# A change to a kernel

A Trainium2 kernel in raw Bass. Each change is traced through the code before it is run; then its result is given, and at the end why.

## The inputs

From the reference program:

~~~python
D_MODEL = 1024
BATCH = 1
SEQ = 256
DEPTH = 2
A_HEADS = 4
A_HEAD_DIM = 128
D_A = A_HEADS * A_HEAD_DIM
CHUNK = 128
B_GROUPS = 4
D_B = D_MODEL - D_A
B_CONV = 3
D_IN_AB = 2 * D_A + 3 * D_B
D_RNN = D_MODEL
LRU_HEADS = 8
LRU_HEAD_DIM = D_RNN // LRU_HEADS
C_CONV = 4
LRU_C = 8.0
N_GROUPS = 4
EXPERTS_PER_GROUP = 8
N_EXPERTS = N_GROUPS * EXPERTS_PER_GROUP
TOP_K = 2
D_EXPERT = 512
MOE_BLOCK = 128
N_EVEN = (DEPTH + 1) // 2
N_ODD = DEPTH // 2
EPS = 1e-6
POOL_WINDOWS = (2, 4, 8, 16)
POOL_GROUPS = len(POOL_WINDOWS)
POOL_GROUP_DIM = D_MODEL // 8
POOL_DIM = POOL_GROUPS * POOL_GROUP_DIM
POOL_WMAX = max(POOL_WINDOWS)
HEAD_DIM = 64
N_Q_HEADS = D_MODEL // 128
N_KV_HEADS = 2
GQA_GROUP = N_Q_HEADS // N_KV_HEADS
ATTN_DIM = N_Q_HEADS * HEAD_DIM
KV_DIM = N_KV_HEADS * HEAD_DIM
WINDOW = 128
BLOCK = 128
ROPE_THETA = 500000.0
ROT_DIM = HEAD_DIM // 4
N_BRANCHES = 2
IN_DIM = POOL_DIM + ATTN_DIM + 2 * KV_DIM + N_BRANCHES * D_MODEL
D_FF = 2816
def setup_inputs(seed=0):
    out = dict(first_inputs(seed))
    for name, value in second_inputs(seed + 1).items():
        if name != "x":
            out[name + "_2"] = value
    return out
def setup_inputs(seed=0):
    import zlib
    import numpy as np
    out = dict(_drawn_inputs(seed))
    spreads = {}
    factors = {'c_b_a': 8.0,
     'c_b_x': 5.849,
     'moe_b_rg': 4.089,
     'q_norm_2': 8.0,
     'k_norm_2': 8.0,
     'sinks_2': 46.118}
    for name, (base, spread) in spreads.items():
        noise = np.random.default_rng([zlib.crc32(name.encode()), seed]).standard_normal(out[name].shape)
        drawn = base * np.exp(spread * noise) if base else spread * noise
        out[name] = __import__('jax').numpy.asarray(drawn.astype(out[name].dtype))
    for name, factor in factors.items():
        out[name] = (out[name] * factor).astype(out[name].dtype)
    return out
~~~

## The kernel

This version passes the check below. Parts that the changes do not touch are left out, as marked.

~~~python
import numpy as np
import concourse.bass as bass
from concourse import mybir
from concourse.alu_op_type import AluOpType as ALU
F32 = mybir.dt.float32
I32 = mybir.dt.int32
BF16 = mybir.dt.bfloat16
F32R = mybir.dt.float32r
ACTF = mybir.ActivationFunctionType
X = mybir.AxisListType.X
P = 128
D = 1024
KD = D // P
T = 256
TT = T // P
# ... lines 16 to 37 left out
CHUNK = 256
RING_F = KD * CHUNK
EXP_F = KD * D_EXP
WORK_F = 8320
SCRATCH_F = 10080
def constant_table():
# ... lines 44 to 46 left out
    parts.append(("before", (i[:, None] < i[None, :]) * 1.0))
# ... lines 48 to 78 left out
def dense_chunks():
# ... lines 80 to 90 left out
    chunks += [(("ab", j), cols("ab_w_in", 0, c * CHUNK), True) for j, c in enumerate((2, 3, 0, 1, 6, 7, 8, 9, 4, 5))]
# ... lines 92 to 99 left out
    for l in range(2):
        for s, w in ((f"f1{l}", "w_ffn1"), (f"m{l}", None), (f"f2{l}", "w_ffn2")):
# ... lines 102 to 106 left out
            chunks += [((s, j), cols("w_in_2", l, c * CHUNK), True) for j, c in enumerate([2, 3, 4, 0, 1] + list(range(5, 13)))]
# ... lines 108 to 112 left out
class Signal:
    def __init__(self, nc, name, known, step=1):
        self.sem, self.step, self.n = nc.alloc_semaphore(name), step, 0
# ... lines 116 to 120 left out
    def value(self, event):
        return self.step if self.known is None else self.known[event]
# ... lines 123 to 125 left out
    def wait_ge(self, signal, *event):
        value = signal.value(event)
        if self.seen.get(signal.name, 0) < value:
            self.seen[signal.name] = value
            self.e.wait_ge(signal.sem, value)
def build(nc, a, out, known):
    G, V, S, TE = nc.gpsimd, nc.vector, nc.scalar, nc.tensor
    PE, ACT, DVE, POOL, SP = (Waiting(e) for e in (nc.tensor, nc.scalar, nc.vector, nc.gpsimd, nc.sync))
    mm = nc.tensor.matmul
    signals = []
    def signal(name, step=1):
# ... lines 137 to 139 left out
    products = signal("products")
    rounded = signal("rounded")
    acted = signal("acted")
    remainder = signal("remainder")
    vec = signal("vec")
    pooled = signal("pooled")
# ... lines 146 to 157 left out
    def place(name, n, dt=F32, at=None):
        if at is None:
            at = top[0]
            top[0] += (4 * n + 63) // 64 * 64
        return nc.alloc_sbuf_tensor_at(name, [P, n], dt, offset=at)[:, :], at
    def k_view(ap, n):
        return ap.rearrange("p (k n) -> p k n", n=n)
    consts, _ = place("consts", n_const)
    small, _ = place("small", n_small)
    xflat, _ = place("xT", KD * T)
    hflat, _ = place("hT", KD * T)
    xT, hT = k_view(xflat, T), k_view(hflat, T)
    work, work_at = place("work", WORK_F)
    rinv, _ = place("rinv", T + 8)
    root_inverse, rinv, of_token = rinv, rinv[:, 0:T], rinv[:, T:T + TT]
    both = [place(n, KD)[0] for n in ("gain_both", "gain_squared")]
    most_tokens, _ = place("most_tokens", 2, I32)
    zeros, _ = place("zeros", 256, F32)
    zeros = nc.alloc_sbuf_tensor_at("zeros16", [P, 512], BF16, offset=_)[:, :]
    probe, _ = place("probe", 1)
    n_route = KD * (N_GROUPS + N_EXP)
    routers, _ = place("routers", 2 * n_route)
    w_route = [k_view(routers[:, l * n_route:(l + 1) * n_route], N_GROUPS + N_EXP) for l in range(2)]
    dense, dense_at = place("dense_ring", RING * RING_F)
    dense_ring = [dense[:, s * RING_F:(s + 1) * RING_F] for s in range(RING)]
    ring3, ring3_at = place("expert_ring_a", 3 * EXP_F)
    lent, lent_at = place("expert_ring_b", 3 * EXP_F)
    assert top[0] <= nc.sbuf_top
    expert_ring = [m[:, s * EXP_F:(s + 1) * EXP_F] for m in (ring3, lent) for s in range(3)]
    extra = [dense[:, s * EXP_F:(s + 1) * EXP_F] for s in range(3)]
    w_halves = [[place(f"w_{h}{i}", RING_F, F32R, lent_at + 4 * (2 * i + j) * RING_F)[0]
                 for j, h in enumerate(("hi", "lo"))] for i in range(2)]
    h_halves = [k_view(place(f"h_{h}", KD * T, F32R, lent_at + 4 * (4 + j) * RING_F)[0], T)
                for j, h in enumerate(("hi", "lo"))]
    hid_halves = [[place(f"hid_{h}{i}", GF * T, F32R, ring3_at + 4 * (2 * i + j) * GF * T)[0]
                   for j, h in enumerate(("hi", "lo"))] for i in range(2)]
    scratch, _ = place("scratch", SCRATCH_F, F32, ring3_at + 16 * GF * T)
    ps = nc.alloc_psum_tensor("ps", [P, 8, 512], F32)
    bank = [ps[:, b, :] for b in range(8)]
    again_done = {(l, tag): (nc.alloc_semaphore(f"pe_{tag}{l}"), nc.alloc_semaphore(f"act_{tag}{l}"),
                             nc.alloc_semaphore(f"dve_{tag}{l}"),
                             [nc.alloc_semaphore(f"matrix{s}_{tag}{l}") for s in range(RING)],
                             nc.alloc_semaphore(f"shift_{tag}{l}"))
                  for l in range(2) for tag in ("more", "rest")}
    turns = nc.alloc_semaphore("turns")
    def C(name):
        return consts[:, cw[name][0]:cw[name][0] + cw[name][1]]
    def small_of(name, at=0, n=None):
        c0, width = sw[name]
        return small[:, c0 + at:c0 + at + (width - at if n is None else n)]
    def view(m, at, n, w=T):
        return m[:, at:at + n * w].rearrange("p (k t) -> p k t", k=n)
    PAD_B = 2
    ab_y, ab_cen = view(work, 0, KD), view(work, 1024, TT, D_A)
# ... lines 212 to 224 left out
    xs = k_view(wk(KD * P), P)
# ... lines 226 to 228 left out
    lg = k_view(wk(TT * (N_GROUPS + N_EXP)), N_GROUPS + N_EXP)
    posm, gates, chosen, tmp_e, one1 = (k_view(wk(TT * N_EXP), N_EXP) for _ in range(5))
    gmx, goh = k_view(wk(TT * 8), 8), k_view(wk(TT * N_GROUPS), N_GROUPS)
    col_of = [gmx[:, :, i:i + 1] for i in range(8)]
    assert at[0] <= WORK_F
    NORM_F = 7168
    square_sum, final_sum = work[:, NORM_F:NORM_F + 2 * T], work[:, NORM_F + 2 * T:NORM_F + 3 * T]
# ... lines 236 to 240 left out
    U, L = N_HEADS, T + EDGE
# ... lines 242 to 246 left out
    qkT = k_view(heads[:, TT * U * HD:], T)
# ... lines 248 to 251 left out
    sig = k_view(wk(16 * T, scratch), T)
# ... lines 253 to 255 left out
    sq = of_tokens(p1)
    prob = [wk(N_Q * P).rearrange("p (h k) -> p h k", h=N_Q), p1.rearrange("p (h k) -> p h k", h=N_Q)]
    poolT, poolY, oT = (k_view(wk(4 * T), T) for _ in range(3))
    v_tok = k_view(wk(TT * P), P)
# ... lines 260 to 262 left out
    y_halves = [k_view(place(f"y_{h}", KD * T, F32R, work_at + 4 * j * KD * T)[0], T) for j, h in enumerate(("hi", "lo"))]
    ms = small_q[:, 0:TT * U].rearrange("p (a u) -> p a u", a=TT)
# ... lines 265 to 269 left out
    place_of = {key: n % RING for n, key in enumerate(order)}
    halved = [key for key, _, split in chunks if split]
    turn = {key: n for n, key in enumerate(halved)}
# ... lines 273 to 276 left out
    def tile_of(ap, key, f):
        if key[1] == "d":
            return ap[:, f * D:(f + 1) * D]
        return k_view(ap, CHUNK)[:, :, f * P:(f + 1) * P]
    def half_of(key, f, j):
        ap = w_halves[turn[key] % 2][j][:, f * D:(f + 1) * D]
        return ap if key[1] == "d" else k_view(ap, P)
    def weights(key):
        return [w.rearrange("p (f j n) -> p f j n", f=2, n=P) for w in w_halves[turn[key] % 2]]
    STAGES = ["ab", "moe0", "lru", "moe1", "f10", "m0", "f20", "f11", "m1", "f21"]
# ... lines 287 to 289 left out
    before = dict(zip(STAGES, ["in"] + STAGES))
# ... lines 291 to 296 left out
    GAIN["f10"] = both[0]
# ... lines 298 to 300 left out
    halves_free = {"ab": None, "lru": None, "f10": None,
                   "m0": (("f10", "u", N_GRP - 1), 1), "f20": (("m0", 12), 1), "f11": (("f20", "u", N_GRP - 1), 1),
                   "m1": (("f11", "u", N_GRP - 1), 1), "f21": (("m1", 12), 1)}
    hT_free = {"lru": (products, "h_tok", "moe0", 3),
               "f10": (products, "h_tok", "moe1", 3)}
    def x_event(s, q):
        p = before[s]
# ... lines 308 to 310 left out
    def over_tiles(row):
        return row.unsqueeze(1).to_broadcast([P, 2, T])
    def seq(ins, *event):
        ins.then_inc(vec.up(*event), 1)
        DVE.e.wait_ge(vec.sem, vec.n)
        DVE.seen[vec.name] = vec.n
    def pool_seq(ins, *event):
        ins.then_inc(pooled.up(*event), 1)
        POOL.e.wait_ge(pooled.sem, pooled.n)
# ... lines 320 to 326 left out
    def places(l):
# ... lines 328 to 335 left out
        last, after = {}, []
        for n, where in enumerate(taken):
            after.append(last.get(where))
            last[where] = n
        return taken, after, last
    PLACES = [places(l) for l in range(2)]
    def matrix_event(l, pr, s):
        ring, i = PLACES[l][0][pr * RING + s]
        at = {"a": 0, "b": 3, "x": 6}[ring] + i
        return (expert_ring + extra)[at], (matrix_loaded + extra_loaded)[at]
    FURTHER = [expert_ring[0:3] + expert_ring[4:6] + [extra[EXTRA[l][1][0] // 2]] for l in range(2)]
    def read_by(l, n):
        pr, s = divmod(n, RING)
        return ("gu", l, pr, s // 2) if s < 4 else ("down", l, pr)
    def last_of(l, *where):
        return read_by(l, PLACES[l][2][where])
    PT_BANK = (0, 1, 4, 5, 6, 7)
    BRANCH_BANK = ((2, 3, 0, 1), (4, 5, 6, 7))
    def pe_program(_):
        emptied = [()] * 8
        def claim(b, *by):
            if emptied[b]:
                PE.wait_ge(*emptied[b])
            emptied[b] = by
        def triple(o, w, x, start, stop, **kw):
            mm(o, w[0], x[0], start=start, stop=False, **kw)
            mm(o, w[0], x[1], start=False, stop=False, **kw)
            return mm(o, w[1], x[0], start=False, stop=stop, **kw)
        def square_mean(s, b):
            claim(b, acted, "rms", s)
            PE.wait_ge(vec if s in ("ab", "lru") else pooled, "ss", s)
            mm(bank[b][:, 0:T], C("mean"), square_sum[:, 0:T], start=True, stop=False)
            ins = mm(bank[b][:, 0:T], C("mean"), square_sum[:, T:2 * T], start=False, stop=True)
            if s in AS_COLUMNS:
                for tt in range(TT):
                    for j in range(2):
                        ins = mm(bank[b][:, T + tt:T + tt + 1], square_sum[:, j * T + tt * P:j * T + (tt + 1) * P],
                                 C("mean")[:, 0:1], start=j == 0, stop=j == 1)
            if s == "f10":
                PE.wait_ge(vec, "final_sum")
                ins = mm(bank[b][:, T:2 * T], C("mean"), final_sum, start=True, stop=True)
            ins.then_inc(products.up("ms", s), 1)
        def tile_products(key, b, ready, x=h_halves, ks=range(KD)):
            w = weights(key)
            for f in range(2):
                PE.wait_ge(remainder, key, f)
                for n, k in enumerate(ks):
                    PE.wait_ge(*ready(k))
                    ins = triple(bank[b][:, f * T:(f + 1) * T], [v[:, f, k, :] for v in w],
                                 [v[:, k, :] for v in x], n == 0, n == KD - 1)
                ins.then_inc(products.up(key, f), 1)
        def token_products(key, b, s):
            w = weights(key)
            PE.wait_ge(remainder, key, 1)
            for tt in range(TT):
                for k in range(KD):
                    PE.wait_ge(remainder, "h", s, k)
                    ins = triple(bank[b][:, tt * CHUNK:(tt + 1) * CHUNK],
                                 [h[:, k, tt * P:(tt + 1) * P] for h in h_halves],
                                 [v[:, :, k, :] for v in w], k == 0, k == KD - 1)
            ins.then_inc(products.up(key, 1), 1)
        def h_of(s):
            return lambda k: (remainder, "h", s, k)
        def project(s, first, ready, ks=range(KD), x=h_halves):
            after = after_of(s)
            for j in range(4):
                claim(1 + j, vec, "x", s, j)
                if (s, first + j) in AS_LOADED:
                    as_loaded((s, first + j), 1 + j, lambda k: (vec, "gy", k // 2), lru_gate)
                else:
# ... lines 406 to 411 left out
        def logits(s, q):
# ... lines 413 to 419 left out
            for k in (2 * q, 2 * q + 1):
                PE.wait_ge(vec, "h", s, k)
                for tt in range(TT):
                    ins = mm(bank[6 + tt][:, 0:n], hT[:, k, tt * P:(tt + 1) * P], w_route[l][:, k, :],
# ... lines 424 to 426 left out
        def sums_of_tokens(s, q):
            if q == 2:
                for tt in range(TT):
                    claim(5 * tt, acted, "rms", s, tt)
                PE.wait_ge(pooled, "ss", s)
            else:
                PE.wait_ge(acted, "sq", s, 3)
            x = k_view(square_sum, T) if q == 2 else pair(squares_of_moe, 3)
            for tt in range(TT):
                for j in range(2):
                    ins = mm(bank[5 * tt][:, 0:1], x[:, j, tt * P:(tt + 1) * P], C("mean")[:, 0:1],
                             start=q == 2 and j == 0, stop=q == 3 and j == 1)
                if q == 3:
                    ins.then_inc(products.up("ms", s, tt), 1)
        def ab():
# ... lines 442 to 447 left out
            for j, b in enumerate((3, 4, 5, 6, 7, 1, 3, 4)):
                claim(b, vec, *out_of[j])
                tile_products(("ab", 2 + j), b, h_of("ab"))
# ... lines 451 to 456 left out
                if j == 6:
# ... lines 458 to 460 left out
                    for h in range(NA):
                        for c in range(TT):
                            ins = mm(bank[h // 2 * 2][:, (h % 2) * T + c * P:(h % 2) * T + (c + 1) * P],
# ... lines 464 to 466 left out
        def lru():
            wa, wx = (k_view(slot(("lru", n))[:, 0:KD * P], P) for n in ("c_w_a", "c_w_x"))
            def gates(g):
                for m in range(2):
                    claim(2 + m, acted, "tanh", g, m)
                    for f in range(2):
                        h = 2 * g + f
                        PE.wait_ge(vec, "xr", h)
                        ins = mm(bank[2 + m][:, f * T:(f + 1) * T], (wa, wx)[m][:, h, :], lru_xr[:, h, :], start=True, stop=True)
                    ins.then_inc(products.up("gate", g, m), 1)
            for j, b in enumerate((0, 1, 2, 0)):
                claim(b, vec, "xr_in", j)
                tile_products(("lru", j), b, h_of("lru"))
# ... lines 480 to 490 left out
                tile_products(("lru", 4 + j), 4 + j, h_of("lru"))
            project("lru", 8, lambda k: (remainder, "gy", k // 2))
        def as_loaded(key, b, ready, x):
            w = k_view(slot(key), CHUNK)
            PE.wait_ge(dense_loaded[place_of[key]], *key)
            for f in range(2):
                for k in range(KD):
                    PE.wait_ge(*ready(k))
                    ins = mm(bank[b][:, f * T:(f + 1) * T], w[:, k, f * P:(f + 1) * P], x[:, k, :], start=k == 0, stop=k == KD - 1)
                ins.then_inc(products.up(key, f), 1)
        def moe(l):
# ... lines 502 to 512 left out
            mm(b7[:, 0:N_EXP], C("before"), chosen[:, 0, :], start=True, stop=True)
            mm(b7[:, N_EXP:2 * N_EXP], C("ones"), chosen[:, 0, :], start=True, stop=False)
            mm(b7[:, N_EXP:2 * N_EXP], C("before"), chosen[:, 1, :], start=False, stop=True)
            mm(b7[:, 2 * N_EXP:3 * N_EXP], C("ones"), chosen[:, 0, :], start=True, stop=False)
            mm(b7[:, 2 * N_EXP:3 * N_EXP], C("ones"), chosen[:, 1, :], start=False, stop=True).then_inc(
# ... lines 518 to 525 left out
        def gather(b):
            for k in range(4 * b, 4 * b + 4):
                for tt in range(TT):
                    ins = mm(bank[b][:, (k % 4) * P:(k % 4 + 1) * P], h_tok[:, tt * D + k * P:tt * D + (k + 1) * P],
                             pick[:, tt * P:(tt + 1) * P], start=tt == 0, stop=tt == TT - 1)
            return ins
        def gate_up(pr, m, matrix, ks=range(KD)):
            half = D_EXP // 2
            for k in ks:
                for x in range(2):
                    w = k_view(matrix[x], D_EXP)
                    for hf in range(2):
                        c = (2 * x + hf) * CAP
                        ins = mm(bank[2 + pr][c:c + CAP, m * half:(m + 1) * half],
# ... lines 540 to 542 left out
        def down_pair(pr, matrix, fs=range(FE)):
            for n in range(2):
                for f in fs:
                    for x in range(2):
                        w = k_view(matrix[x], D)
                        c = (f % 2) * P + x * 2 * CAP + (f // 2) * CAP
                        r0 = (2 * pr + x) * CAP
                        ins = mm(bank[6 + n][r0:r0 + CAP, :], hidT[pr][:, c:c + CAP],
# ... lines 551 to 556 left out
        def combine(b, q):
            for j in range(2):
                ins = mm(bank[b][:, j * T:(j + 1) * T], y_slots[:, (2 * q + j) * P:(2 * q + j + 1) * P], spread,
                         start=True, stop=True)
            return ins
        def quad(l, qd):
# ... lines 563 to 604 left out
            for q, b in enumerate((5, 0, 1, 4)):
# ... lines 606 to 620 left out
        def further(l, tag, passes):
            fp, fa, fv, fm, _ = again_done[l, tag]
            with TE.Fori(0, passes) as p:
                with TE.Fori(0, QUADS) as g:
# ... lines 625 to 642 left out
                    for q, b in enumerate((5, 0, 1, 4)):
# ... lines 644 to 646 left out
        def ffn(s):
# ... lines 648 to 654 left out
            def down(g):
# ... lines 656 to 663 left out
                for n, (f, k) in enumerate(steps):
# ... lines 665 to 673 left out
            for q in range(4):
                claim(4 + q, vec, "x", s, q)
                mm(bank[4 + q], zeros[:, 0:P], zeros[:, :], start=True, stop=False, skip_group_check=True)
# ... lines 677 to 680 left out
        def mix(l):
            s = f"m{l}"
            for j in range(13):
# ... lines 684 to 702 left out
                if j == 8:
# ... lines 704 to 706 left out
                    for i in range(4):
                        for g in range(2):
                            r = slice(g * HD, (g + 1) * HD)
                            mm(bank[2 * g + i // 2][:, (i % 2) * 2 * P:(i % 2 + 1) * 2 * P], qkT[r, i, P:2 * P], qkT[r, 4, :],
                               start=True, stop=True)
                            ins = mm(bank[4 + g][:, i * P:(i + 1) * P], qkT[r, i, 0:P], qkT[r, 4, 0:P],
                                     start=True, stop=True)
                    ins.then_inc(products.up("scores", s), 1)
                if j == 11:
                    PE.wait_ge(dense_loaded[place_of[s, "pool_w"]], s, "pool_w")
                    wp = k_view(slot((s, "pool_w"))[:, 0:4 * P], P)
                    PE.wait_ge(pooled, "pool", s)
                    for b in range(2):
                        claim(b, vec, "poolY", s, 2 * b + 1)
                    for g in range(4):
                        ins = mm(bank[g // 2][:, (g % 2) * T:(g % 2 + 1) * T], wp[:, g, :], poolT[:, g, :], start=True, stop=True)
# ... lines 723 to 743 left out
            for j in range(4):
                for g in range(2):
# ... lines 746 to 748 left out
                    mm(o[:, 0:P], v[0], pT_of(0, h, 0), start=True, stop=True)
                    mm(o[:, P:2 * P], v[0], pT_of(1, h, 0), start=True, stop=False)
                    ins = mm(o[:, P:2 * P], v[1], pT_of(1, h, 1), start=False, stop=True)
# ... lines 752 to 757 left out
        def branch(s, br, i):
# ... lines 759 to 761 left out
            w = k_view(slot((s, name, c)), 512)
            b = BRANCH_BANK[br][i]
            claim(b, vec, "merge", s, br, i)
            for f in range(2):
                for k in range(4):
                    ins = mm(bank[b][:, f * T:(f + 1) * T], w[:, k, (2 * q + f) * P:(2 * q + f + 1) * P],
# ... lines 768 to 784 left out
    def act_program(_):
# ... lines 786 to 791 left out
        def hi(key, halves=(0, 1)):
            ACT.wait_ge(dense_loaded[place_of[key]], *key)
            for f in halves:
                if turn[key] >= 2:
                    ACT.wait_ge(products, *used(halved[turn[key] - 2], f))
                if key[0] in ("lru", "f10"):
                    ACT.wait_ge(products, *last_of(0 if key[0] == "lru" else 1, "b", turn[key] % 2))
                S.copy(half_of(key, f, 0), tile_of(slot(key), key, f)).then_inc(rounded.up(key, f), 1)
        def square_for_tokens(s, q):
# ... lines 801 to 803 left out
            S.activation(pair(squares_of_moe, q), pair(xT, q), ACTF.Square).then_inc(acted.up("sq", s, q), 1)
        def gained(s, q):
# ... lines 806 to 808 left out
            elif s == "f10":
# ... lines 810 to 813 left out
            for k in (2 * q, 2 * q + 1):
                S.activation(h_halves[0][:, k, :], xT[:, k, :], ACTF.Copy, scale=GAIN[s][:, k:k + 1]).then_inc(
                    rounded.up("h", s, k), 1)
        def squares(s):
            if s in hT_free:
                ACT.wait_ge(*hT_free[s])
            elif s != "ab":
                ACT.wait_ge(products, "ms", before[s])
            for q in range(4):
                S.activation(pair(hT, q), pair(xT, q), ACTF.Square).then_inc(acted.up("sq", s, q), 1)
        def rms_later(s, b):
            ACT.wait_ge(products, "ms", s)
            n = T + TT if s in AS_COLUMNS else T
            S.activation(root[:, 0:n], bank[b][:, 0:n], ACTF.Sqrt, bias=C("eps")).then_inc(acted.up("rms", s), 1)
        def ab():
            hi(("ab", 0))
# ... lines 830 to 832 left out
            hi(("ab", 1))
# ... lines 834 to 836 left out
            hi(("ab", 2))
            rms_later("ab", 0)
            hi(("ab", 3))
# ... lines 840 to 847 left out
            for j in range(2):
                hi(("ab", 4 + j))
# ... lines 850 to 859 left out
            hi(("ab", 6))
            ACT.wait_ge(vec, "var")
            S.activation(ab_stat[:, 8:10], ab_stat[:, 8:10], ACTF.Sqrt).then_inc(acted.up("std"), 1)
            for n in (7, 8, 9, 10):
                hi(("ab", n))
            for q in range(4):
                ACT.wait_ge(products, ("ab", 9), 1)
                ACT.wait_ge(vec, *(("yb", q - 2) if q > 1 else ("ya", 2 * q + 1)))
                S.copy(pair(h_halves[0], q), pair(ab_y, q)).then_inc(rounded.up("y", q), 1)
            hi(("ab", 11))
            project("ab", 10, [("ab", 12), ("ab", 13)])
        def project(s, first, ahead):
            after = after_of(s)
            for j in range(4):
                if j:
                    (gained if after in LATER else square_for_tokens)(after, j - 1)
                if j < len(ahead):
                    hi(ahead[j])
# ... lines 878 to 880 left out
        def lru():
            for q in range(4):
                gained("lru", q)
            hi(("lru", 1))
            table(ACTF.Sqrt)
            squares("lru")
            hi(("lru", 2))
            rms_later("lru", 3)
            hi(("lru", 3))
# ... lines 890 to 918 left out
            hi(("lru", 4))
            first_tap(1)
            hi(("lru", 5))
# ... lines 922 to 925 left out
            hi(("lru", 6))
            gates(2)
            gates(3)
            hi(("lru", 7))
# ... lines 930 to 935 left out
            for g in range(4):
                ACT.wait_ge(vec, "gy", g)
                ACT.wait_ge(products, ("lru", 7), 1)
                S.copy(pair(h_halves[0], g), pair(lru_gate, g)).then_inc(rounded.up("gy", g), 1)
            project("lru", 8, [("lru", 10), ("lru", 11)])
        def moe(l):
            s = f"moe{l}"
            for tt in range(TT):
                ACT.wait_ge(products, "ms", s, tt)
# ... lines 945 to 968 left out
        def quad(l, qd):
# ... lines 970 to 982 left out
            if qd == QUADS - 1:
                hi(("f10", "g", 0) if l else ("lru", 0))
# ... lines 985 to 1007 left out
        def ffn(s):
            if s == "f10":
# ... lines 1010 to 1012 left out
            hi((s, "u", 0))
# ... lines 1014 to 1021 left out
            for n in range(N_GRP):
                if n:
                    hi((s, "d", n - 1))
                else:
                    hi((s, "g", 1))
                    rms_later(s, 3)
                    hi((s, "u", 1))
                    if s == "f10":
                        rms_final()
                silu(n)
                if n and n + 1 < N_GRP:
                    hi((s, "g", n + 1))
                hid_hi(n)
                if n and n + 1 < N_GRP:
                    hi((s, "u", n + 1))
            hi((s, "d", N_GRP - 1))
            if s != "f21":
                after = STAGES[STAGES.index(s) + 1]
                hi((after, 0) if after[0] == "m" else (after, "g", 0))
# ... lines 1041 to 1065 left out
        def mix(l):
            s = f"m{l}"
            hi((s, 1))
            for j in range(13):
                if j + 2 < 13:
                    hi((s, j + 2))
# ... lines 1072 to 1083 left out
                if j == 3:
                    ACT.wait_ge(acted, "qkv", s, 2)
                    S.activation(sq.rearrange("p a u c -> p (a u) c"), qk.rearrange("p a u c -> p (a u) c"),
                                 ACTF.Square).then_inc(acted.up("qk_sq", s), 1)
                    mf = ms.rearrange("p a u -> p (a u)")
# ... lines 1089 to 1106 left out
            hi((s, 13))
            hi((s, 14))
# ... lines 1109 to 1117 left out
        for l in range(2):
            ffn(f"f1{l}")
            mix(l)
            ffn(f"f2{l}")
    def dve_program(_):
        def lo(key, halves=(0, 1)):
            for f in halves:
                DVE.wait_ge(rounded, key, f)
                V.tensor_tensor(half_of(key, f, 1), tile_of(slot(key), key, f), half_of(key, f, 0).bitcast(F32),
                                ALU.subtract).then_inc(remainder.up(key, f), 1)
        def lo_pair(event, halves, src, q):
            DVE.wait_ge(rounded, *event)
            V.tensor_tensor(pair(halves[1], q), pair(src, q), pair(halves[0], q).bitcast(F32),
                            ALU.subtract).then_inc(remainder.up(*event), 1)
        def less(s, q):
            for k in (2 * q, 2 * q + 1):
                DVE.wait_ge(rounded, "h", s, k)
                DVE.wait_ge(*x_event(s, q))
                V.scalar_tensor_tensor(h_halves[1][:, k, :], xT[:, k, :], GAIN[s][:, k:k + 1], h_halves[0][:, k, :].bitcast(F32),
                                       ALU.mult, ALU.subtract).then_inc(remainder.up("h", s, k), 1)
        def reciprocal_later(s):
            DVE.wait_ge(acted, "rms", s)
            n = T + TT if s in AS_COLUMNS else T
            seq(V.reciprocal(root_inverse[:, 0:n], root[:, 0:n]), "rinv", s)
        def add_to_x(s, q, b, scale):
            if s == "f10":
                DVE.wait_ge(vec, "x_final", 2 * q + 1)
            xs_ = xflat[:, q * 2 * T:(q + 1) * 2 * T]
            V.scalar_tensor_tensor(xs_, bank[b], scale, xs_, ALU.mult, ALU.add).then_inc(vec.up("x", s, q), 1)
        def project(s, first, ahead, scale):
            for j in range(4):
                if j < len(ahead):
                    lo(ahead[j])
                DVE.wait_ge(products, (s, first + j), 1)
                add_to_x(s, j, 1 + j, scale)
                if after_of(s) in LATER:
                    less(after_of(s), j)
                else:
                    for k in (2 * j, 2 * j + 1):
                        DVE.wait_ge(vec, "x", s, j)
                        V.tensor_scalar(hT[:, k, :], xT[:, k, :], GAIN[after_of(s)][:, k:k + 1], None, ALU.mult).then_inc(
                            vec.up("h", after_of(s), k), 1)
        def entry():
            V.memset(zeros[:, :], 0.0).then_inc(vec.up("zeros"), 1)
            DVE.wait_ge(small_loaded)
            V.tensor_tensor(both[0], FINAL, small_of("ln_ffn1_2", 0, KD), ALU.mult).then_inc(vec.up("gain_both"), 1)
            V.tensor_tensor(both[1], FINAL, FINAL, ALU.mult).then_inc(vec.up("gain_squared"), 1)
            lambdas()
        def ab():
            lo(("ab", 0))
            for q in range(4):
                less("ab", q)
            lo(("ab", 1))
            DVE.wait_ge(acted, "sq", "ab", 1)
            seq(V.tensor_tensor(square_sum, hflat[:, 0:2 * T], hflat[:, 2 * T:4 * T], ALU.add))
            for q in (2, 3):
                DVE.wait_ge(acted, "sq", "ab", q)
                seq(V.tensor_tensor(square_sum, square_sum, hflat[:, 2 * q * T:2 * (q + 1) * T], ALU.add),
                    *(("ss", "ab") if q == 3 else ()))
            V.memset(ab_gx[:, :, 0:PAD_B], 0.0).then_inc(vec.up("edge"), 1)
            lo(("ab", 2))
            reciprocal_later("ab")
            seq(V.tensor_tensor(rinv_squared, rinv, rinv, ALU.mult))
            lo(("ab", 3))
            DVE.wait_ge(consts_loaded)
            DVE.wait_ge(ws_loaded)
            for h in range(NA):
                V.tensor_tensor(ws_rows[:, h, :], ws_rows[:, h, :], C("causal"), ALU.mult).then_inc(vec.up("ws", h), 1)
            sums, less_mean, std, less_std = (ab_stat[:, i:i + 2] for i in (0, 4, 8, 10))
            for j, b in enumerate((3, 4)):
                DVE.wait_ge(products, ("ab", 2 + j), 1)
                V.tensor_tensor(pair(ab_y, j), two(bank[b]), over_tiles(rinv), ALU.mult).then_inc(vec.up("us", j), 1)
                lo(("ab", 4 + j))
                if j == 0:
                    DVE.wait_ge(acted, "v", 1)
                    parts = ab_stat[:, 0:4].rearrange("p (a j) -> p a j", j=2)
                    seq(V.tensor_tensor(less_mean, parts[:, :, 0], parts[:, :, 1], ALU.add))
                    seq(V.tensor_scalar(less_mean, less_mean, -1.0 / D_A, None, ALU.mult), "less_mean")
            for j, b in enumerate((5, 6)):
# ... lines 1197 to 1201 left out
                lo(("ab", 6 + j))
# ... lines 1203 to 1208 left out
            for j, b in enumerate((7, 1)):
# ... lines 1210 to 1217 left out
                lo(("ab", 8 + j))
            DVE.wait_ge(products, ("ab", 8), 1)
            V.tensor_tensor(pair(ab_y, 2), two(bank[3]), pair(ab_acc, 0), ALU.mult).then_inc(vec.up("yb", 0), 1)
            lo(("ab", 10))
# ... lines 1222 to 1225 left out
            for h in range(NA):
                m = bank[h // 2 * 2][:, (h % 2) * T:(h % 2 + 1) * T].rearrange("p (c t) -> p c t", c=TT)
                bias = small_of("a_ws_b", h * P, P).unsqueeze(1).to_broadcast([P, TT, P])
# ... lines 1229 to 1233 left out
            for q in range(4):
                lo_pair(("y", q), h_halves, ab_y, q)
            lo(("ab", 11))
# ... lines 1237 to 1245 left out
            seq(V.tensor_scalar(s, y, 2.0, None, ALU.add))
            seq(V.reciprocal(s, s))
            seq(V.tensor_tensor(s, s, y, ALU.mult))
            seq(V.tensor_tensor(s2, s, s, ALU.mult))
            terms = 9
            seq(V.tensor_scalar(pol, s2, 1.0 / (2 * terms + 1), 1.0 / (2 * terms - 1), ALU.mult, ALU.add))
            for n in range(terms - 2, -1, -1):
                seq(V.tensor_tensor(pol, pol, s2, ALU.mult))
                seq(V.tensor_scalar(pol, pol, 1.0 / (2 * n + 1), None, ALU.add))
            seq(V.tensor_tensor(pol, pol, s, ALU.mult))
            seq(V.tensor_scalar(s, lam, 0.0, None, ALU.min))
            seq(V.scalar_tensor_tensor(pol, pol, -2.0, s, ALU.mult, ALU.add))
            seq(V.tensor_scalar(lru_cst[:, 0, :], pol, 4.0, None, ALU.mult))
            seq(V.tensor_scalar(lru_cst[:, 1, :], pol, -4.0, None, ALU.mult))
            seq(V.tensor_scalar(lru_cst[:, 4, :], small_of("c_b_a"), 0.5, None, ALU.mult))
            seq(V.tensor_scalar(lru_cst[:, 5, :], small_of("c_b_x"), 0.5, None, ALU.mult), "half_b")
        def lru():
            for q in range(4):
                less("lru", q)
            lo(("lru", 1))
            DVE.wait_ge(acted, "sq", "lru", 1)
            seq(V.tensor_tensor(square_sum, hflat[:, 0:2 * T], hflat[:, 2 * T:4 * T], ALU.add))
            for q in (2, 3):
                DVE.wait_ge(acted, "sq", "lru", q)
                seq(V.tensor_tensor(square_sum, square_sum, hflat[:, 2 * q * T:2 * (q + 1) * T], ALU.add),
                    *(("ss", "lru") if q == 3 else ()))
            lo(("lru", 2))
            seq(V.memset(lru_pad[:, :, 0:PAD_C], 0.0), "pad")
            reciprocal_later("lru")
            def scaled_input(j):
                DVE.wait_ge(products, ("lru", j), 1)
                seq(V.tensor_tensor(lru_pad[:, 2 * j:2 * j + 2, PAD_C:], two(bank[(0, 1, 2, 0)[j]]), over_tiles(rinv), ALU.mult),
                    "xr_in", j)
            def convolve(j):
                DVE.wait_ge(acted, "tap", j)
                for tap in (1, 2, 3):
                    for c in (2 * j, 2 * j + 1):
                        if tap > 1:
                            DVE.wait_ge(vec, "conv", tap - 1, c)
                        V.scalar_tensor_tensor(lru_xr[:, c, :], lru_pad[:, c, tap:tap + T], small_of("c_conv_w", tap * KD + c, 1),
                                               lru_xr[:, c, :], ALU.mult, ALU.add).then_inc(
                                                   vec.up(*(("xr", c) if tap == 3 else ("conv", tap, c))), 1)
            def factors(g):
                DVE.wait_ge(acted, "tanh", g, 1)
                DVE.wait_ge(vec, "xr", 2 * g + 1)
                V.scalar_tensor_tensor(pair(lru_bx, g), pair(lru_bx, g), 1.0, pair(lru_xr, g), ALU.add, ALU.mult).then_inc(
# ... lines 1292 to 1301 left out
            lo(("lru", 3))
            convolve(0)
            scaled_input(1)
            lo(("lru", 4))
            convolve(1)
            scaled_input(2)
            lo(("lru", 5))
# ... lines 1309 to 1314 left out
            lo(("lru", 6))
# ... lines 1316 to 1321 left out
            lo(("lru", 7))
# ... lines 1323 to 1336 left out
            for g in range(4):
                lo_pair(("gy", g), h_halves, lru_gate, g)
            project("lru", 8, [("lru", 10), ("lru", 11)], 0.5)
        def bc(ap, m):
            return ap.to_broadcast([P, TT, m])
        def first_max(dst, values, rank, m, mx, mi):
            seq(V.tensor_reduce(mx, values, X, ALU.max))
            seq(V.tensor_tensor(dst, values, bc(mx, m), ALU.is_equal))
            seq(V.tensor_tensor(dst, dst, rank.unsqueeze(1).to_broadcast([P, TT, m]), ALU.mult))
            seq(V.tensor_reduce(mi, dst, X, ALU.max))
            seq(V.tensor_tensor(dst, dst, bc(mi, m), ALU.is_equal))
        def route(l):
# ... lines 1349 to 1359 left out
            in_g = goh.unsqueeze(3).to_broadcast([P, TT, N_GROUPS, PER_GROUP])
# ... lines 1361 to 1374 left out
            seq(V.scalar_tensor_tensor(posm, k_view(bank[7][:, 0:TT * N_EXP], N_EXP), 1.0, chosen, ALU.add, ALU.mult))
# ... lines 1376 to 1402 left out
        def picks(es, tt):
            iota = C("iota").unsqueeze(1).to_broadcast([P, QUAD, CAP])
            slot_of = posm[:, tt, es].unsqueeze(2).to_broadcast([P, QUAD, CAP])
            return V.tensor_tensor(k_view(pick[:, tt * P:(tt + 1) * P], CAP), slot_of, iota, ALU.is_equal)
        def picks_of_gates(es, tt):
            gate_of = gates[:, tt, es].unsqueeze(2).to_broadcast([P, QUAD, CAP])
            return V.tensor_tensor(k_view(pick_g[:, tt * P:(tt + 1) * P], CAP), k_view(pick[:, tt * P:(tt + 1) * P], CAP),
# ... lines 1410 to 1415 left out
        def quad(l, qd):
# ... lines 1417 to 1442 left out
            if qd == QUADS - 1:
                lo(("f10", "g", 0) if l else ("lru", 0))
# ... lines 1445 to 1448 left out
            for q, b in enumerate((5, 0, 1, 4)):
# ... lines 1450 to 1459 left out
        def further(l, tag, passes):
            fp, fa, fv, _, shift = again_done[l, tag]
            with V.Fori(0, passes) as p:
# ... lines 1463 to 1465 left out
                with V.Fori(0, QUADS) as g:
# ... lines 1467 to 1483 left out
                    for q, b in enumerate((5, 0, 1, 4)):
                        add_quad(b, q).then_inc(fv, 1)
                    V.wait_ge(fv, it * 14 + 14)
        def final_squares():
            DVE.wait_ge(vec, "gain_squared")
            for k in range(KD):
                DVE.wait_ge(acted, "sq", "f10", k // 2)
# ... lines 1491 to 1496 left out
        def mean_final():
            DVE.wait_ge(acted, "rms", "f10")
# ... lines 1499 to 1501 left out
        def scale_final():
            DVE.wait_ge(acted, "rms_final")
            seq(V.reciprocal(rinv, mean_of))
            seq(V.tensor_tensor(rinv, rinv, rinv_final, ALU.mult), "rinv", "f10")
# ... lines 1506 to 1509 left out
        def ffn(s):
            if s == "f10":
                for q in range(4):
                    less(s, q)
            lo((s, "u", 0))
            def scaled(kind, n):
                b, to = 2 * (n % 2) + (kind == "up"), (silu_f if kind == "gate" else hid_f)[n % 2]
                DVE.wait_ge(products, (s, kind[0], n), 1)
                if n >= 2:
                    DVE.wait_ge(vec, "hid", s, n - 2)
                    DVE.wait_ge(rounded, "hid", s, n - 2)
                    DVE.wait_ge(remainder, "hid", s, n - 2)
                V.tensor_tensor(two(to), two(bank[b]), over_tiles(rinv), ALU.mult).then_inc(vec.up(kind, s, n), 1)
            def hidden(n):
                DVE.wait_ge(acted, "silu", s, n)
                DVE.wait_ge(vec, "up", s, n)
                V.tensor_tensor(hid_f[n % 2], silu_f[n % 2], hid_f[n % 2], ALU.mult).then_inc(vec.up("hid", s, n), 1)
                DVE.wait_ge(rounded, "hid", s, n)
                DVE.wait_ge(vec, "hid", s, n)
                V.tensor_tensor(hid_halves[n % 2][1], hid_f[n % 2], hid_halves[n % 2][0].bitcast(F32),
                                ALU.subtract).then_inc(remainder.up("hid", s, n), 1)
            for n in range(N_GRP):
                if n:
                    lo((s, "d", n - 1))
                else:
                    lo((s, "g", 1))
                    if s == "f10":
                        final_squares()
                        mean_final()
                        lo((s, "u", 1))
                        scale_final()
                    else:
                        reciprocal_later(s)
                scaled("gate", n)
                if n and n + 1 < N_GRP:
                    lo((s, "g", n + 1))
                scaled("up", n)
                if n == 0 and s != "f10":
                    lo((s, "u", 1))
                hidden(n)
                if n and n + 1 < N_GRP:
                    lo((s, "u", n + 1))
                if s == "f10" and n == 1:
                    x_final()
            key = (s, "d", N_GRP - 1)
            lo(key)
            if s != "f21":
                after = STAGES[STAGES.index(s) + 1]
                lo((after, 0) if after[0] == "m" else (after, "g", 0))
# ... lines 1559 to 1565 left out
        def head_norm(s):
            l = int(s[1])
            qf, sf = qk.rearrange("p a u c -> p (a u) c"), sq.rearrange("p a u c -> p (a u) c")
            mf = ms.rearrange("p a u -> p (a u)")
# ... lines 1570 to 1575 left out
            seq(V.tensor_tensor(qf, qf, mf.unsqueeze(2).to_broadcast([P, TT * U, HD]), ALU.mult))
            yield
            for tt in range(TT):
                for (u0, u1, g) in ((0, N_Q, "q_norm_2"), (N_Q, U, "k_norm_2")):
                    gain = small_of(g, l * HD, HD).unsqueeze(1).to_broadcast([P, u1 - u0, HD])
# ... lines 1581 to 1583 left out
            for tt in range(TT):
                c, sn = (C(n)[:, tt * HALF_ROT:(tt + 1) * HALF_ROT].unsqueeze(1).to_broadcast([P, U, HALF_ROT])
                         for n in ("cos", "sin"))
                for i, (x, f) in enumerate(((x1, c), (x2, sn), (x2, c), (x1, sn))):
# ... lines 1588 to 1594 left out
        def softmax(s, blk):
# ... lines 1596 to 1601 left out
            for q in range(8 // nh):
                ins = V.scalar_tensor_tensor(
                    pb[:, q * nh:(q + 1) * nh, :], bank[q if blk else 4 + q].rearrange("p (h k) -> p h k", h=nh), HD ** -0.5,
                    band.unsqueeze(1).to_broadcast([P, nh, w]), ALU.mult, ALU.add)
# ... lines 1606 to 1613 left out
            yield
            DVE.wait_ge(acted, "exp", s, blk)
            seq(V.tensor_tensor(sm, sm, sk, ALU.add))
            seq(V.reciprocal(sm, sm))
            seq(V.tensor_tensor(pb, pb, sm.unsqueeze(2).to_broadcast([P, N_Q, w]), ALU.mult), "prob", s, blk)
        def merge(s, br, i):
            b, k0 = BRANCH_BANK[br][i], 2 * i
            DVE.wait_ge(products, "branch", s, br, i)
            DVE.wait_ge(acted, "sig", s, 12)
            dst = merged[:, k0:k0 + 2, :] if br == 0 else sig[:, 8 + k0:8 + k0 + 2, :]
            seq(V.scalar_tensor_tensor(dst, sig[:, br * 8 + k0:br * 8 + k0 + 2, :], 1.0, two(bank[b]), ALU.add, ALU.mult),
                "merge", s, br, i)
            if br == 1:
                m = merged[:, k0:k0 + 2, :]
                V.tensor_tensor(m, m, dst, ALU.add).then_inc(vec.up("merged", s, i), 1)
                lo_pair(("merged", s, i), y_halves, merged, i)
        def mix(l):
            s = f"m{l}"
            lo((s, 1))
            heads_parts, past, own = head_norm(s), softmax(s, 1), softmax(s, 0)
            for j in range(13):
                if j + 2 < 13:
                    lo((s, j + 2))
                if j == 12:
                    next(own)
                if j == 1:
                    reciprocal_later(s)
                elif 3 <= j < 5:
                    b = 6 + j % 2
                    DVE.wait_ge(products, (s, j), 1)
                    DVE.wait_ge(pooled, "edges", s)
                    V.tensor_tensor(uT[:, 2 * (j - 3):2 * (j - 3) + 2, EDGE:], two(bank[b]), over_tiles(rinv), ALU.mult).then_inc(
                        vec.up("u", s, j), 1)
                elif j >= 5:
                    b, c = 6 + j % 2, 2 * (j - 5)
                    DVE.wait_ge(products, (s, j), 1)
                    V.tensor_tensor(sig[:, c:c + 2, :], two(bank[b]), over_tiles(rinv), ALU.mult).then_inc(
                        vec.up("scaled", s, j), 1)
                if 3 <= j < 6:
                    next(heads_parts)
                    if j == 4:
                        next(heads_parts)
# ... lines 1656 to 1668 left out
                DVE.wait_ge(products, "pT", s, b)
                V.tensor_copy(pT[:, 4 * b * P:4 * (b + 1) * P], bank[PT_BANK[b]]).then_inc(vec.up("pT", s, b), 1)
            for i in (2, 3):
                merge(s, 0, i)
            lo((s, 13))
            lo((s, 14))
            for i in range(4):
                merge(s, 1, i)
            project(s, 13, [(s, 15), (s, 16), (f"f2{l}", "g", 0)], 0.5)
        entry()
        ab()
        for l in range(2):
            moe(l)
            if l == 0:
                lru()
        for l in range(2):
            ffn(f"f1{l}")
            mix(l)
            ffn(f"f2{l}")
    def pool_program(_):
        def sums(s):
            q = [hflat[:, i * 2 * T:(i + 1) * 2 * T] for i in range(4)]
            POOL.wait_ge(acted, "sq", s, 1)
            if s != "f10":
                POOL.wait_ge(products, "ms", before[s])
            pool_seq(G.tensor_tensor(square_sum, q[0], q[1], ALU.add))
            for i in (2, 3):
                POOL.wait_ge(acted, "sq", s, i)
                pool_seq(G.tensor_tensor(square_sum, square_sum, q[i], ALU.add), *(("ss", s) if i == 3 else ()))
        def pools(s):
            if s == "m1":
                POOL.wait_ge(vec, "merged", "m0", 3)
            for buf in (uT, s2, s4):
                ins = G.memset(buf[:, :, 0:EDGE], 0.0)
            pool_seq(ins, "edges", s)
            POOL.wait_ge(vec, "u", s, 4)
            src, dst = uT, s2
            for n, w in enumerate(WINDOWS):
                sh = w // 2
                pool_seq(G.tensor_tensor(dst[:, n:, EDGE:L], src[:, n:, EDGE:L], src[:, n:, EDGE - sh:L - sh], ALU.add))
                G.tensor_scalar(poolT[:, n, EDGE:], dst[:, n, 2 * EDGE:L], 1.0 / w, None, ALU.mult)
                pool_seq(G.tensor_tensor(poolT[:, n, 0:EDGE], dst[:, n, EDGE:2 * EDGE],
                                         C("rcount")[:, n * EDGE:(n + 1) * EDGE], ALU.mult))
                pool_seq(G.tensor_tensor(poolT[:, n, :], poolT[:, n, :], uT[:, n, EDGE:L], ALU.subtract),
                         *(("pool", s) if n == 3 else ()))
                src, dst = dst, (s4 if dst is s2 else s2)
        def first_sums(s):
            q = [work[:, 2048 + i * 2 * T:2048 + (i + 1) * 2 * T] for i in range(3)]
            POOL.wait_ge(acted, "sq", s, 1)
            pool_seq(G.tensor_tensor(square_sum, q[0], q[1], ALU.add))
            POOL.wait_ge(acted, "sq", s, 2)
            pool_seq(G.tensor_tensor(square_sum, square_sum, q[2], ALU.add), "ss", s)
        for s in ROUTED:
            first_sums(s)
        for s in LATER:
            sums(s)
            if s[0] == "m":
                pools(s)
    def sp_program(_):
        sync = nc.sync
        def load(dst, src, s):
            sync.dma_start(dst, src).then_inc(s.up(), 16)
        def dense_load(n):
            key = order[n]
            if n >= RING:
                old = order[n - RING]
                if old in splits:
                    SP.wait_ge(remainder, old, 1)
                elif old in AS_LOADED:
                    SP.wait_ge(products, old, 1)
                elif old[0] == "lru":
                    SP.wait_ge(products, "gate", 3, 1)
                elif old[1] == "pool_w":
                    SP.wait_ge(products, "poolY", old[0])
                else:
                    SP.wait_ge(products, "branch", old[0], 0 if old[1] == "wp" else 1, 2 * old[2] + 1)
# ... lines 1745 to 1760 left out
        def experts(l, first, last):
            for n in range(first, last):
# ... lines 1763 to 1774 left out
                elif old != 1 and n != N_MATRIX - 1:
                    if old is not None:
# ... lines 1777 to 1823 left out
        for l in range(2):
# ... lines 1825 to 1828 left out
            for i, both in enumerate(EXTRA[l]):
# ... lines 1830 to 1859 left out
def lay_out(inputs):
# ... lines 1861 to 1879 left out
    dense = np.zeros((len(chunks), P, RING_F), np.float32)
    for i, (_, layout, _) in enumerate(chunks):
# ... lines 1882 to 1901 left out
~~~

## The check

Each version is built for the chip and then run in the instruction-level simulator with its race detector on. The run must end, and the outputs must be finite and agree with the reference within bounds. A version can fail by a data race, a semaphore race, a deadlock, NaN or inf, wrong values, a read of memory that it has not written, or a refusal by the build. The simulator fills memory that was never written with NaN and refuses most reads of bytes that still belong to an earlier tile.

## Change 1, to the kernel above

~~~diff
--- before.py
+++ after.py
@@ -187,8 +187,8 @@
     extra = [dense[:, s * EXP_F:(s + 1) * EXP_F] for s in range(3)]
     w_halves = [[place(f"w_{h}{i}", RING_F, F32R, lent_at + 4 * (2 * i + j) * RING_F)[0]
                  for j, h in enumerate(("hi", "lo"))] for i in range(2)]
-    h_halves = [k_view(place(f"h_{h}", KD * T, F32R, lent_at + 4 * (4 + j) * RING_F)[0], T)
-                for j, h in enumerate(("hi", "lo"))]
+    h_both = place("h_hi_lo", 2 * KD * T, F32R, lent_at + 16 * RING_F)[0].rearrange("p (j k t) -> p k j t", j=2, k=KD)
+    h_halves = [h_both[:, :, j, :] for j in range(2)]
     hid_halves = [[place(f"hid_{h}{i}", GF * T, F32R, ring3_at + 4 * (2 * i + j) * GF * T)[0]
                    for j, h in enumerate(("hi", "lo"))] for i in range(2)]
     scratch, _ = place("scratch", SCRATCH_F, F32, ring3_at + 16 * GF * T)
@@ -358,6 +358,9 @@
                 PE.wait_ge(*emptied[b])
             emptied[b] = by
         def triple(o, w, x, start, stop, **kw):
+            if len(x) == 3:
+                mm(o, w[1], x[0], start=start, stop=False, **kw)
+                return mm(o.unsqueeze(1).to_broadcast([P, 2, T]), w[0], x[2], start=False, stop=stop, **kw)
             mm(o, w[0], x[0], start=start, stop=False, **kw)
             mm(o, w[0], x[1], start=False, stop=False, **kw)
             return mm(o, w[1], x[0], start=False, stop=stop, **kw)
@@ -382,7 +385,7 @@
                 for n, k in enumerate(ks):
                     PE.wait_ge(*ready(k))
                     ins = triple(bank[b][:, f * T:(f + 1) * T], [v[:, f, k, :] for v in w],
-                                 [v[:, k, :] for v in x], n == 0, n == KD - 1)
+                                 [v[:, k, :] for v in x] + ([h_both[:, k, :, :]] if x is h_halves else []), n == 0, n == KD - 1)
                 ins.then_inc(products.up(key, f), 1)
         def token_products(key, b, s):
             w = weights(key)
~~~

### Trace

1. The hunks:
   - Hunk 1 replaces the two SBUF tensors `h_hi` and `h_lo` with one, `h_hi_lo`. It is viewed as `h_both` [P, k, j, t], and `h_halves` becomes two slices of it.
   - Hunk 2 adds a branch to `triple` for `len(x) == 3`. It issues two matmuls in place of three, and the second has an output with a repeated dimension.
   - Hunk 3 makes `tile_products` append `h_both[:, k, :, :]` when `x is h_halves`. This touches whichever bank `b` is passed, columns f*256 to f*256+255. No semaphore changes.

2. Do the bytes move? `RING_F = KD * CHUNK = 8*256 = 2048`. The old tensors start at `lent_at + 4*(4+j)*2048`, so hi is at +32768 and lo at +40960, each 8192 bytes long. The new tensor starts at `lent_at + 16*2048 = +32768` and holds 2*8*256 = 4096 floats, which is 16384 bytes. With order (j k t), j=0 covers +32768 and j=1 covers +40960. The addresses are identical, so overlap with the expert ring's slots is unchanged.

3. Are the slices the same for other users? `h_both[:, :, j, :]` has shape [P, 8, 256] with steps 256 and 1, like the old `k_view`. `h_halves[0][:, k, :]` in `gained`, `h_halves[1][:, k, :]` in `less` and `h[:, k, tt*P:(tt+1)*P]` in `token_products` address as before. `pair` is left out, but it receives an AP of the same shape and steps. The dtype stays F32R.

4. Which callers reach the new branch? `token_products` passes a two-element list of `w` views as x, so it takes the old path. In `tile_products` the default `x=h_halves` is the same list object, so identity holds; with `y_halves` the list stays at two. The bodies of `down` and of part of `project` are left out.

5. Shapes at f=0, k=0: `w[1]` is [P,128], x[0] is [P,256] and the output is bank columns 0..255. The second matmul moves `h_both[:, 0, :, :]`, [P,2,256] with steps 2048 and 1: 512 columns, the moving limit. Its output `o.unsqueeze(1).to_broadcast([P, 2, T])` is [P,2,256] with steps 0 and 1, also 512 columns inside one 2 KiB bank. Partitions come from dim 0 on both. Sizes agree.

6. Are both halves ready when the wide matmul reads them? `PE.wait_ge(*ready(k))` waits for `remainder` on "h", y or gy. The lo subtract follows `DVE.wait_ge(rounded, ...)`, so its increment implies that hi is written too. The weight halves are covered by `PE.wait_ge(remainder, key, f)`. `x[1]` is read no earlier than in the old order, whose second matmul already read it.

7. Accumulation at k=0: `w[1], x[0]` carries `start=True`, clears the bank × quadrant bits, overwrites 256 columns and sets their bits. The wide matmul carries `start=False`. Its columns 0..255 add w_hi·x_hi, then columns 256..511 revisit the same addresses and add w_hi·x_lo. At k=4 every bit is already set. At k=7 the last matmul carries `stop=True`. The total is w_lo·x_hi + w_hi·x_hi + w_hi·x_lo, the same three terms in another order.

8. Could one of the two visits be lost? The Trainium skill's PSUM page says a matmul without `first_mm` adds, element by element, where the bit is set, and its TensorE page streams one column per cycle. The two visits to an address are 256 columns apart. The warning on destinations named twice is stated for DMA. For a PE output with step 0 the Trainium skill gives no measurement. If the duplicates were instead gathered and stored once, w_hi·x_hi would vanish and the values would be grossly wrong. This stays a real risk, with no printed line showing such a loss.

9. f=1 with `start=True` at k=0 clears the bits of the whole bank, but the f=0 group is complete by then, and MATMULs complete in program order. The clear leaves data alone, as with the old triple.

10. Semaphores: `ins` is still the last matmul of the pair at k=7, and `products.up(key, f)` fires once per f. Readers of h wait on the same counts. PE's in-order completion makes the last matmul cover the first.

11. Weighing: layout, waits, shapes and flags close. The riskiest access is the step-0 PSUM output; the per-element accumulation rule after `start=n == 0` closes it as documented. Should that fail, wrong values would be the sign. A pass is the forecast, with modest confidence.

Verdict before the run: it passes the check (chance of passing: 56 in 100).

### Result

The version was refused by the build.

~~~text
AssertionError: Matmult output 0 (ps): the access pattern [[4096, 128], [0, 2], [1, 256]] ([step, count] pairs, steps in elements) names some elements more than once. No semaphore wait can go between two writes of one instruction, and bass does not define which of them stays (an accumulating DMA loses additions). Name each element once, or split the instruction into several, each waiting for the one before to complete.
  line 773, in pe_program: ab()
  line 453, in ab: tile_products(("ab", 2 + j), b, h_of("ab"))
  line 387, in tile_products: ins = triple(bank[b][:, f * T:(f + 1) * T], [v[:, f, k, :] for v in w],
  line 363, in triple: return mm(o.unsqueeze(1).to_broadcast([P, 2, T]), w[0], x[2], start=False, stop=stop, **kw)
~~~

## Why change 1 failed

Another version passed the same check. Against the failing version (the hunks that bear on the fault; 7 others are left out):

~~~diff
--- before.py
+++ after.py
@@ -187,8 +187,8 @@
     extra = [dense[:, s * EXP_F:(s + 1) * EXP_F] for s in range(3)]
     w_halves = [[place(f"w_{h}{i}", RING_F, F32R, lent_at + 4 * (2 * i + j) * RING_F)[0]
                  for j, h in enumerate(("hi", "lo"))] for i in range(2)]
-    h_both = place("h_hi_lo", 2 * KD * T, F32R, lent_at + 16 * RING_F)[0].rearrange("p (j k t) -> p k j t", j=2, k=KD)
-    h_halves = [h_both[:, :, j, :] for j in range(2)]
+    h_halves = [k_view(place(f"h_{h}", KD * T, F32R, lent_at + 4 * (4 + j) * RING_F)[0], T)
+                for j, h in enumerate(("hi", "lo"))]
     hid_halves = [[place(f"hid_{h}{i}", GF * T, F32R, ring3_at + 4 * (2 * i + j) * GF * T)[0]
                    for j, h in enumerate(("hi", "lo"))] for i in range(2)]
     scratch, _ = place("scratch", SCRATCH_F, F32, ring3_at + 16 * GF * T)
@@ -358,15 +358,12 @@
                 PE.wait_ge(*emptied[b])
             emptied[b] = by
         def triple(o, w, x, start, stop, **kw):
-            if len(x) == 3:
-                mm(o, w[1], x[0], start=start, stop=False, **kw)
-                return mm(o.unsqueeze(1).to_broadcast([P, 2, T]), w[0], x[2], start=False, stop=stop, **kw)
             mm(o, w[0], x[0], start=start, stop=False, **kw)
             mm(o, w[0], x[1], start=False, stop=False, **kw)
             return mm(o, w[1], x[0], start=False, stop=stop, **kw)
         def square_mean(s, b):
             claim(b, acted, "rms", s)
-            PE.wait_ge(vec if s in ("ab", "lru") else pooled, "ss", s)
+            PE.wait_ge(vec, "ss", s)
             mm(bank[b][:, 0:T], C("mean"), square_sum[:, 0:T], start=True, stop=False)
             ins = mm(bank[b][:, 0:T], C("mean"), square_sum[:, T:2 * T], start=False, stop=True)
             if s in AS_COLUMNS:
@@ -385,7 +382,7 @@
                 for n, k in enumerate(ks):
                     PE.wait_ge(*ready(k))
                     ins = triple(bank[b][:, f * T:(f + 1) * T], [v[:, f, k, :] for v in w],
-                                 [v[:, k, :] for v in x] + ([h_both[:, k, :, :]] if x is h_halves else []), n == 0, n == KD - 1)
+                                 [v[:, k, :] for v in x], n == 0, n == KD - 1)
                 ins.then_inc(products.up(key, f), 1)
         def token_products(key, b, s):
             w = weights(key)
~~~

The message names the output of the new second matmul: `o.unsqueeze(1).to_broadcast([P, 2, T])`. `o` is `bank[b][:, f * T:(f + 1) * T]`, which is 256 columns. `unsqueeze(1)` followed by the broadcast gives it a middle dimension of count 2 and step 0, and that is the printed pattern `[[4096, 128], [0, 2], [1, 256]]`. The 4096 is one partition's row of `ps`, 8 banks of 512 floats. The instruction therefore produces 512 columns for 256 addresses, so each element is named twice.

The rule comes from the message: one instruction may not name an output element more than once, because no semaphore wait can go between two writes of one instruction, and which of them stays is not defined. The builder applies it to this matmul although the second visit was meant to accumulate. The assertion fires in `ab()`, at `tile_products(("ab", 2 + j), b, h_of("ab"))`, while the program is being built.

The repair deletes the `len(x) == 3` branch and the appended `h_both[:, k, :, :]`, so `triple` again issues three matmuls, each naming its 256 columns once. That removes the repeated output itself rather than hiding it from the check. Restoring the two separate tensors in `h_halves` is not needed for the cure, since both layouts put the halves at the same bytes.

On a chip. The build refuses this version, so no program exists and nothing reaches a chip.

The trace in hindsight. Step 8 went wrong. It asked the right question about a "PE output with step 0", noted that the DMA page's warning on destinations named twice "is stated for DMA", and then treated the case only as possible wrong values. Step 11 closed it with the per-element accumulation rule, which describes a matmul that adds to what TensorE wrote before; it does not say that one instruction may visit an element twice. Step 7 had already counted the second visit, columns 256..511, as an addition and so reached the full total; no printed text supports that, and the message says that which write stays is not defined. Step 5 compared column counts, 512 against 512, and stopped there, without asking whether the builder admits a repeated output.

The printed line `o.unsqueeze(1).to_broadcast([P, 2, T])` used as a destination was the sign: the other `to_broadcast` operands whose use is printed in the kernel are inputs. The DMA page gives the same reason as the message, that no wait can go between two writes of one DMA. The builder's check is printed only in the message, so the trace could not quote it, but a refusal should have been weighed beside wrong values. The address arithmetic of step 2 recounts correctly.

To carry over. When a change gives a matmul's output a broadcast dimension, count how often each output element is named: a step of 0 with a count above 1 is refused by the build, even where accumulation was intended.
